# A change to a kernel

A Trainium2 kernel in raw Bass. Each change is traced through the code before it is run; then its result is given, and at the end why.

## The inputs

From the reference program:

~~~python
D_MODEL = 2048
BATCH = 1
SEQ = 256
DEPTH = 1
CHUNK = 64
N_META = 16
N_HEADS = 32
N_KV_HEADS = 8
HEAD_DIM = 64
GQA_GROUP = N_HEADS // N_KV_HEADS
WINDOW = 128
WINDOW_CHUNKS = WINDOW // CHUNK
N_BUCKETS = 32
MAX_DISTANCE = 128
SSD_EXPAND = 2
D_INNER = SSD_EXPAND * D_MODEL
SSD_HEAD_DIM = 64
SSD_HEADS = D_INNER // SSD_HEAD_DIM
SSD_GROUPS = 8
HEADS_PER_GROUP = SSD_HEADS // SSD_GROUPS
D_STATE = 128
CONV_WIDTH = 4
D_FF = 4 * D_MODEL
LN_EPS = 1e-5
RMS_EPS = 1e-5
ALPHA = (2 * DEPTH) ** 0.25
BETA = (8 * DEPTH) ** -0.25
NEG_INF = -1e30
Q_DIM = N_HEADS * HEAD_DIM
KV_DIM = N_KV_HEADS * HEAD_DIM
BC_DIM = SSD_GROUPS * D_STATE
XBC_DIM = D_INNER + 2 * BC_DIM
SPLIT_SIZES = (D_MODEL, D_MODEL, Q_DIM, KV_DIM, KV_DIM, D_INNER, XBC_DIM, SSD_HEADS)
SPLIT_POINTS = [int(v) for v in np.cumsum(SPLIT_SIZES)[:-1]]
IN_DIM = int(sum(SPLIT_SIZES))
V_START = SPLIT_POINTS[3]
V_END = SPLIT_POINTS[4]
kernel_name = "hybrid_swa_sink_ssd_sqrelu_deepnorm_meta"
~~~

The reference program's inputs, by name, type and shape:

~~~text
x: float32 [1, 256, 2048]
meta_tokens: float32 [16, 2048]
rel_bias: float32 [32, 32]
ln_in_g: float32 [2048]
ln_in_b: float32 [2048]
w_in: float32 [1, 2048, 17472]
b_in: float32 [1, 17472]
conv_w: float32 [1, 4, 6144]
conv_b: float32 [1, 6144]
dt_bias: float32 [1, 64]
a_log: float32 [1, 64]
d_skip: float32 [1, 64]
ssd_norm_w: float32 [1, 4096]
attn_sinks: float32 [1, 32]
w_attn_br: float32 [1, 2048, 2048]
w_ssd_br: float32 [1, 4096, 2048]
w_out: float32 [1, 2048, 2048]
ln1_g: float32 [1, 2048]
ln1_b: float32 [1, 2048]
w_up: float32 [1, 2048, 8192]
w_down: float32 [1, 8192, 2048]
ln2_g: float32 [1, 2048]
ln2_b: float32 [1, 2048]
~~~

## The kernel

This version passes the check below. Parts that the changes do not touch are left out, as marked.

~~~python
from contextlib import ExitStack
import numpy as np
import concourse.bass as bass
from concourse import mybir
F32 = mybir.dt.float32
F32R = mybir.dt.float32r
ALU = mybir.AluOpType
ACT = mybir.ActivationFunctionType
AXX = mybir.AxisListType.X
P = 128
D = 2048
SEQ = 256
META = 16
NTOK = META + SEQ
KT = D // P
HEADS, KVH, HD = 32, 8, 64
DIN = 4096
GROUPS = 8
EPG = 8
SH = 64
DFF = 8192
UT = 32
EPS = 1e-5
ALPHA = 2.0 ** 0.25
TAB = 416
KEYS0 = META + P
SCW = KEYS0 + 2 * P
NEG = -1e30
C_K, C_DT, C_V, C_QG, C_F1, C_PA, C_SSD, C_F2, C_PB, C_WO = 0, 4, 5, 9, 41, 47, 63, 143, 153, 185
C_UP = (201, 265)
C_DN = (233, 297)
CHUNKS = 329
T_K, T_DT, T_V, T_QG, T_F1, T_PA, T_SSD, T_F2, T_PB, T_WO = 0, 4, 5, 9, 41, 47, 63, 127, 137, 153
T_UP = (161, 201)
T_DN = (193, 233)
O_LNG, O_LNB, O_L1G, O_L1B, O_BQ, O_BK, O_BG, O_BX, O_CB, O_CW, O_NW, O_BV = (
    0, 16, 32, 48, 64, 80, 84, 116, 164, 212, 404, 436)
NCOL = 440
R_SINK, R_BDT, R_DTB, R_ALOG, R_DSK = 0, 32, 96, 160, 224
NROW = 288
def build(nc, w, x, meta, consts, onehot, relb, cols, rows, bz, lnrows, out):
    table = nc.dram_tensor("rel_table", (P, HEADS, TAB), F32, kind="Internal").ap()
    gates = nc.dram_tensor("gate_rows", (32, P, SEQ), F32, kind="Internal").ap()
    mixa = nc.dram_tensor("mix_a_rows", (16, P, SEQ), F32, kind="Internal").ap()
    base = -(-nc.sbuf_base // 128) * 128
    def place(name, shape, dt, at):
        size = 4 * int(np.prod(shape[1:]))
        assert base + at + size <= nc.sbuf_top, name
        return nc.alloc_sbuf_tensor_at(name, shape, dt, offset=base + at)
    raw = place("raw", [P, 4, 2048], F32, 0)
    whi = place("whi", [P, 4, 1024], F32R, 32768)
    wlo = place("wlo", [P, 4, 1024], F32R, 49152)
    H = place("H", [P, KT, 2, NTOK], F32R, 65536)
    U = place("U", [P, UT, 2, SEQ], F32R, 100352)
    at = 165888
    cm = place("cm", [P, 4, P], F32, at)
    col = place("col", [P, NCOL], F32, at + 2048)
    row = place("row", [P, NROW], F32, at + 3808)
    dt = place("dt", [P, 3, SH], F32, at + 4960)
    dta = place("dta", [P, 3, SH], F32, at + 5728)
    ea = place("ea", [P, 2, SH], F32, at + 6496)
    dtdec = place("dtdec", [P, 2, SH], F32, at + 7008)
    etot = place("etot", [P, SH], F32, at + 7520)
    mv = place("mv", [P, 3, 2], F32, at + 7776)
    rstd = place("rstd", [P, 4], F32, at + 7808)
    stats = place("stats", [P, 3, 4, 6], F32, at + 7840)
    mhalf = place("mhalf", [P, 2], F32, at + 8128)
    tiny = place("tiny", [P, 32], F32, at + 8160)
    tmp = place("tmp", [P, 2, SEQ], F32, at + 8288)
    F = at + 10368
    ident, tri_incl, tri_after, ones = (cm[:, i, :] for i in range(4))
    xt = place("xt", [P, 3, D], F32, F)
    lt = place("lt", [P, 2, NTOK], F32, F + 24576)
    oh = place("oh", [32, TAB], F32, F + 26752)
    rb = place("rb", [32, HEADS], F32, F + 28416)
    tt = place("tt", [32, TAB], F32, F + 28544)
    dtT = place("dtT", [SH, NTOK], F32, F + 30208)
    dtw = place("dtw", [P, 6, 192], F32, F + 32768)
    V = place("V", [P, 3, 512], F32, F)
    K = place("K", [P, 4, NTOK], F32, F + 6144)
    qcur = place("qcur", [P, 2, SEQ], F32, F + 10496)
    vcur = place("vcur", [P, 4, P], F32, F + 12544)
    bias = place("bias", [P, 2, 2, SCW], F32, F + 15168)
    S = place("S", [P, 2, SCW], F32, F + 21824)
    ptb = place("ptb", [P, 2, 384], F32, F + 25152)
    ptm = place("ptm", [META, 2, P], F32, F + 28224)
    smx = place("smx", [P, 2, 16], F32, F + 30272)
    VT = place("VT", [P, 4, NTOK], F32, F + 37376)
    kcur = place("kcur", [P, SCW], F32, F + 41728)
    gin = place("gin", [P, 2, SEQ], F32, F + 45056)
    xtok = place("xtok", [P, 3, 512], F32, F)
    btok = place("btok", [P, 2, P], F32, F + 6144)
    bc = place("bc", [P, 2, NTOK], F32, F + 7168)
    z = place("z", [P, 2, 2, 512], F32, F + 9344)
    pre = place("pre", [P, 2, NTOK + 3], F32, F + 17536)
    post = place("post", [P, 2, NTOK], F32, F + 19744)
    M = place("M", [P, 2, EPG, P], F32, F + 21920)
    dta2 = place("dta2", [P, 2, 2, SH], F32R, F + 49664)
    tri_r = place("tri_r", [P, P], F32R, F + 50688)
    R = [U[:, 28 + 2 * i:30 + 2 * i, :, :].rearrange("p a b n -> p (a b n)") for i in range(2)]
    cbm = place("cbm", [P, 2, P], F32, F + 30112)
    xdt = place("xdt", [P, 2, 512], F32, F + 31136)
    xs = place("xs", [P, 512], F32, F + 35232)
    st = place("st", [P, 2, 512], F32, F + 37280)
    yo = place("yo", [P, 512], F32, F + 41376)
    y = place("y", [P, 2, 512], F32, F + 43424)
    bzr = place("bzr", [P, 512], F32, F + 47520)
    res = place("res", [P, 2, D], F32, F)
    gb = place("gb", [P, 2, D], F32, F + 16384)
    gin2 = place("gin2", [P, 2, SEQ], F32, F + 32768)
    mixin2 = place("mixin2", [P, 2, SEQ], F32, F + 34816)
    lt1 = place("lt1", [P, 2, SEQ], F32, F + 36864)
    outt = place("outt", [P, 2, D], F32, F + 32768)
    ctx = ExitStack()
    with ctx:
        main = [ctx.enter_context(nc.psum_tensor(f"main{i}", [P, 512], F32)) for i in range(4)]
        X01 = ctx.enter_context(nc.psum_tensor("X01", [P, 1024], F32))
        X2 = ctx.enter_context(nc.psum_tensor("X2", [P, 512], F32))
        X3 = ctx.enter_context(nc.psum_tensor("X3", [P, 512], F32))
        def sem(name):
            return ctx.enter_context(nc.semaphore(name))
        chunk_loaded = [sem(f"chunk_loaded{i}") for i in range(4)]
        hi_ready = sem("hi_ready")
        lo_ready = sem("lo_ready")
        pe_halves = sem("pe_halves")
        first_tile = sem("first_tile")
        half_out = sem("half_out")
        bank_free = sem("bank_free")
        x_loaded = [sem(f"x_loaded{i}") for i in range(3)]
        const_loaded = sem("const_loaded")
        buckets_loaded = sem("buckets_loaded")
        table_stored = [sem(f"table_stored{i}") for i in range(4)]
        ln_stats = sem("ln_stats")
        ln_variance = sem("ln_variance")
        ln_rstd = sem("ln_rstd")
        ln_normed = sem("ln_normed")
        ln_turned = sem("ln_turned")
        ln_affine = sem("ln_affine")
        ln_hi = sem("ln_hi")
        ln_lo = sem("ln_lo")
        fills = sem("fills")
        table_made = sem("table_made")
        table_copied = sem("table_copied")
        dt_turned = sem("dt_turned")
        dt_steps = sem("dt_steps")
        dt_biased = sem("dt_biased")
        dt_exps = sem("dt_exps")
        dt_sums = sem("dt_sums")
        dt_factors = sem("dt_factors")
        values_again = sem("values_again")
        bias_loaded = [sem(f"bias_loaded{i}") for i in range(2)]
        value_turned = sem("value_turned")
        value_ready = sem("value_ready")
        kv_current = sem("kv_current")
        gate_stored = [sem(f"gate_stored{i}") for i in range(2)]
        scores_made = sem("scores_made")
        scores_biased = sem("scores_biased")
        scores_max = sem("scores_max")
        max_negated = sem("max_negated")
        probs_exp = sem("probs_exp")
        probs_denominator = sem("probs_denominator")
        probs_ready = sem("probs_ready")
        probs_turned = sem("probs_turned")
        turned_copied = sem("turned_copied")
        turned_meta_copied = sem("turned_meta_copied")
        heads_out = sem("heads_out")
        attention_hi = sem("attention_hi")
        attention_lo = sem("attention_lo")
        gate_loaded = [sem(f"gate_loaded{i}") for i in range(2)]
        gate_sigmoid = sem("gate_sigmoid")
        mix_gated = sem("mix_gated")
        mix_ready = sem("mix_ready")
        mix_stored = [sem(f"mix_stored{i}") for i in range(2)]
        bz_loaded = sem("bz_loaded")
        z_silu = sem("z_silu")
        pad_zeroed = sem("pad_zeroed")
        convolved = sem("convolved")
        conv_silu = sem("conv_silu")
        ssd_turned = sem("ssd_turned")
        ssd_turned_copied = sem("ssd_turned_copied")
        decay_rows_ready = sem("decay_rows_ready")
        state_input = sem("state_input")
        x_times_dt = sem("x_times_dt")
        x_times_skip = sem("x_times_skip")
        cb_made = sem("cb_made")
        log_decays_made = sem("log_decays_made")
        state_sums = sem("state_sums")
        state_read = sem("state_read")
        block_out = sem("block_out")
        cb_masked = sem("cb_masked")
        decays_exp = sem("decays_exp")
        decays_cb = sem("decays_cb")
        state_ready = sem("state_ready")
        state_out = sem("state_out")
        y_summed = sem("y_summed")
        y_gated = sem("y_gated")
        y_squares = sem("y_squares")
        y_normed = sem("y_normed")
        y_turned = sem("y_turned")
        ssd_hi = sem("ssd_hi")
# ... lines 201 to 216 left out
        def _(sp):
# ... lines 218 to 222 left out
            def load(s, slot):
                sp.wait_ge(lo_ready, 2 * s - 6)
                sp.dma_start(raw[:, slot, :], w[s]).then_inc(chunk_loaded[slot], 16)
# ... lines 226 to 229 left out
                def part(q0, q1, c0, key0, n, shift):
                    src = bass.AP(table.tensor, 2 * hp * TAB + q0 * (HEADS * TAB - 1) + shift + key0,
                                  [[HEADS * TAB - 1, q1 - q0], [TAB, 2], [1, n]])
                    sp.dma_start(b[q0:q1, :, c0:c0 + n], src).then_inc(bias_loaded[buf], 16)
# ... lines 234 to 241 left out
            sp.wait_ge(table_stored[0], 16)
            sp.wait_ge(fills, 4)
            for hp in range(2):
                load_bias(hp, hp, False)
# ... lines 246 to 263 left out
        def _(pe):
            def hi(h, a, b):
                return whi[:, h % 4, a:b]
            def lo(h, a, b):
                return wlo[:, h % 4, a:b]
# ... lines 269 to 313 left out
            def tokens_of(k, part, tok):
                if source[0] == "H":
                    return H[:, k, part, 0:META] if tok == 0 else H[:, k, part, META + (tok - 1) * P:META + tok * P]
                return U[:, k, part, (tok - 1) * P:tok * P]
# ... lines 318 to 322 left out
            u_high = lambda k: U[:, k, 0, :]
            ln_banks = (X01[:, 0:512], X01[:, 512:1024], X2[:, :], X3[:, :])
            def turn_input(k):
                if k >= 4:
                    pe.wait_ge(ln_affine, k - 3)
                bank = ln_banks[k % 4]
                pe.transpose(bank[:, 0:META], xt[0:META, 0, k * P:(k + 1) * P], ident[0:META, 0:META])
                pe.transpose(bank[:, META:META + P], xt[:, 1, k * P:(k + 1) * P], ident)
                pe.transpose(bank[:, META + P:NTOK], xt[:, 2, k * P:(k + 1) * P], ident).then_inc(ln_turned, 1)
# ... lines 332 to 382 left out
            def turn_value(m):
                pe.wait_ge(bank_free, T_V + m + 1)
                if m > 0:
                    pe.wait_ge(value_ready, m)
                pe.transpose(X3[0:META, 0:P], VT[:, m, 0:META], ident)
                pe.transpose(X3[:, P:2 * P], VT[:, m, META:META + P], ident)
                pe.transpose(X3[:, 2 * P:3 * P], VT[:, m, META + P:NTOK], ident).then_inc(value_turned, 1)
            for c in range(4):
                pe.wait_ge(bank_free, T_V + c - 3)
# ... lines 392 to 400 left out
            def dt_decays():
                pe.wait_ge(dt_steps, 21)
                pe.matmul(X2[:, 0:SH], tri_incl, dta[:, 1, :], start=True, stop=True)
                pe.matmul(X2[:, SH:2 * SH], tri_incl, dta[:, 2, :], start=True, stop=True)
                pe.matmul(X2[0:META, 2 * SH:3 * SH], cm[0:META, 2, 0:META], dta[0:META, 0, :],
                          start=True, stop=True)
                pe.matmul(X2[:, 3 * SH:4 * SH], tri_after, dta[:, 1, :], start=True, stop=True)
                pe.matmul(X2[:, 4 * SH:5 * SH], ones, dta[:, 1, :], start=True, stop=True).then_inc(dt_sums, 1)
            def first(n):
                return isinstance(n, int) and n == 0
            def scores(hp, qbuf, kvc):
                pe.wait_ge(bank_free, 2 * hp + T_QG + 1)
                pe.wait_ge(kv_current, kvc)
                if not first(hp):
                    pe.wait_ge(scores_biased, 2 * hp)
# ... lines 416 to 423 left out
            def turn_probs(n, b, out):
                pe.wait_ge(probs_ready, 2 * n + 2)
                if not first(n):
                    pe.wait_ge(turned_copied, n)
                    pe.wait_ge(turned_meta_copied, n)
                if not (isinstance(n, int) and n < 3):
                    pe.wait_ge(attention_lo, out)
                pe.transpose(X01[:, 512:640], S[:, b, META:KEYS0], ident)
                pe.transpose(X01[:, 640:768], S[:, b, KEYS0:KEYS0 + P], ident)
                pe.transpose(X01[:, 768:896], S[:, b, KEYS0 + P:SCW], ident)
                pe.transpose(X3[0:META, SEQ:SEQ + P], S[:, b, 0:META], ident).then_inc(probs_turned, 1)
            def pair_out(hp, kvc):
                pe.wait_ge(turned_copied, 2 * hp + 2)
                pe.wait_ge(turned_meta_copied, 2 * hp + 2)
                pe.wait_ge(kv_current, kvc)
                if not first(hp):
                    pe.wait_ge(attention_lo, hp)
                for q0, seg, src, a, start, stop in ((0, 0, ptm, 0, True, False), (0, 1, ptb, 0, False, True),
                                                     (P, 3, ptb, P, True, False), (P, 2, ptb, SEQ, False, True)):
                    n = META if seg == 0 else P
                    for par in range(2):
                        p0 = 64 * par
                        m = pe.matmul(X3[p0:p0 + 64, q0:q0 + P], vcur[0:n, seg, p0:p0 + 64],
                                      src[0:n, par, a:a + P], start=start, stop=stop)
                m.then_inc(heads_out, 2)
            def attention(it, c, steps_of):
                if c % 2 == 1 and steps_of(c - 1):
                    scores(4 * it + c // 2, (c // 2) % 2, 2 * it + 1)
                if steps_of(c - 3):
                    turn_probs(8 * it + c - 3, (c - 3) % 2, 4 * it + (c - 3) // 2 - c % 2)
                if c % 2 == 1 and steps_of(c - 5):
                    pair_out(4 * it + (c - 5) // 2, 2 * it + 2 if c >= 5 else 2 * it)
            def qg_steps(it, steps_of):
                for c in range(8):
                    pe.wait_ge(bank_free, 8 * it + T_QG + c - 3)
                    feature_tile(8 * it + C_QG + c, (C_QG + c) % 4, main[(T_QG + c) % 4], h_all, h_hi)
                    attention(it, c, steps_of)
                    if isinstance(it, int) and c == 0:
                        turn_value(3)
                        dt_decays()
# ... lines 464 to 472 left out
            with pe.Fori(0, 4) as it:
                for c in range(4):
                    pe.wait_ge(bank_free, 4 * it + T_PA + c - 3)
                    feature_tile(4 * it + C_PA + c, (C_PA + c) % 4, main[(T_PA + c) % 4], u_all, u_high, k0=16)
            def turn_x(n_turn, n_act, src, cols_=3):
                pe.wait_ge(conv_silu, n_act)
                if not (isinstance(n_turn, int) and n_turn == 1):
                    pe.wait_ge(ssd_turned_copied, n_turn - 1)
                pe.transpose(X3[0:META, 0:P], src[:, 0:META], ident)
                m = pe.transpose(X3[:, P:2 * P], src[:, META:META + P], ident)
                if cols_ == 3:
                    m = pe.transpose(X3[:, 2 * P:3 * P], src[:, META + P:NTOK], ident)
                m.then_inc(ssd_turned, 1)
            def log_decays():
                for i in range(2):
                    o = X01[:, i * 512:(i + 1) * 512]
                    pe.matmul(o, tri_r[:, :], R[0][:, i * 512:(i + 1) * 512], start=True, stop=False)
                    m = pe.matmul(o, tri_r[:, :], R[1][:, i * 512:(i + 1) * 512], start=False, stop=True)
                m.then_inc(log_decays_made, 1)
            def ssd_side(g, c, prev):
                if c == 0 and prev is not None:
                    turn_x(5 * prev + 5, 6 * prev + 6, post[:, 1, :])
                if c == 1 and prev is not None:
                    pe.wait_ge(ssd_turned_copied, 5 * prev + 5)
                    for t in range(2):
                        m = pe.matmul(X3[:, t * P:(t + 1) * P], bc[:, 0, META + t * P:META + (t + 1) * P],
                                      bc[:, 1, META + t * P:META + (t + 1) * P], start=True, stop=True)
                    m.then_inc(cb_made, 1)
# ... lines 501 to 506 left out
                if c == 2 and prev is not None:
# ... lines 508 to 513 left out
                    pe.matmul(X2[:, :], btok[:, 1, :], xs[:, :], start=True, stop=True).then_inc(state_sums, 1)
                    pe.matmul(X3[:, :], bc[:, 1, META:META + P], st[:, 0, :], start=True,
                              stop=True).then_inc(state_read, 1)
                if c in (3, 4) and prev is not None:
# ... lines 518 to 528 left out
                    if t == 0:
                        pe.wait_ge(state_out, 2 * prev + 1)
                        pe.matmul(X3[:, :], bc[:, 1, META + P:NTOK], st[:, 1, :], start=True,
                                  stop=True).then_inc(state_read, 1)
                if c == 5 and g is not None:
                    if prev is not None:
                        pe.wait_ge(state_out, 2 * prev + 2)
                    turn_x(5 * g + 1, 6 * g + 1, bc[:, 0, :], cols_=2)
                if c in (6, 7) and prev is not None:
                    t = c - 6
# ... lines 539 to 591 left out
            def turn_rows(k):
                pe.wait_ge(ln_normed, 3 + 2 * (k // 4) + 2)
                if k >= 4:
                    pe.wait_ge(ln_affine, KT + k - 3)
                for t in range(2):
                    m = pe.transpose(ln_banks[k % 4][:, t * P:(t + 1) * P], res[:, t, k * P:(k + 1) * P], ident)
                m.then_inc(ln_turned, 1)
# ... lines 599 to 601 left out
                def up_steps(it, c0=0):
                    for c in range(c0, 4):
                        pe.wait_ge(bank_free, 4 * it + T_UP[f] + c - 3)
                        feature_tile(4 * it + C_UP[f] + c, (C_UP[f] + c) % 4, main[(T_UP[f] + c) % 4], h_all, h_hi)
# ... lines 606 to 609 left out
                def down_steps(it):
                    for c in range(16):
                        sb = c // 8
                        if c % 8 == 0:
                            pe.wait_ge(bank_free, 4 * it + T_DN[f] + 2 * sb - 2)
                        if c < 8:
                            pe.wait_ge(u_lo, 32 * f + 4 * c + 4)
                        banks = (main[(T_DN[f] + 2 * sb) % 4], main[(T_DN[f] + 2 * sb + 1) % 4])
                        if c % 8 == 7:
                            last_chunk(16 * it + C_DN[f] + c, (C_DN[f] + c) % 4, banks, 7)
                        else:
                            token_chunk(16 * it + C_DN[f] + c, (C_DN[f] + c) % 4, banks, (1, 2), c % 8, 8)
                with pe.Fori(0, 2) as it:
                    down_steps(it)
                source[0] = "H"
        @block.scalar
        def _(act):
            def split_hi(s, cm4, count):
                for h in range(2):
                    if h == 0:
                        act.wait_ge(chunk_loaded[cm4], 16 * count)
                    if not (isinstance(s, int) and s < 2):
                        act.wait_ge(pe_halves, 2 * s + h - 3)
                    act.activation(whi[:, (2 * cm4 + h) % 4, :], raw[:, cm4, h * 1024:(h + 1) * 1024],
                                   ACT.Copy).then_inc(hi_ready, 1)
            def split_static(s):
                split_hi(s, s % 4, s // 4 + 1)
            act.dma_start(cm[:, :, :], consts).then_inc(const_loaded, 16)
            act.dma_start(col[:, :], cols).then_inc(const_loaded, 16)
            act.dma_start(row[:, :], rows.partition_broadcast(P)).then_inc(const_loaded, 16)
            act.dma_start(oh[:, :], onehot).then_inc(buckets_loaded, 16)
            act.dma_start(rb[:, :], relb).then_inc(buckets_loaded, 16)
            split_static(0)
            act.wait_ge(const_loaded, 48)
            ln_banks = (X01[:, 0:512], X01[:, 512:1024], X2[:, :], X3[:, :])
            split_static(1)
            for k in range(KT):
                act.wait_ge(ln_turned, k + 1)
                if k >= 2:
                    act.wait_ge(ln_lo, k - 1)
                gain, off = col[:, O_LNG + k:O_LNG + k + 1], col[:, O_LNB + k:O_LNB + k + 1]
                if k % 2 == 1:
                    act.activation(H[:, k, 0, :], ln_banks[k % 4][:, 0:NTOK], ACT.Identity, bias=off, scale=gain)
                act.activation(lt[:, k % 2, :], ln_banks[k % 4][:, 0:NTOK], ACT.Identity, bias=off,
                               scale=gain).then_inc(ln_affine, 1)
            split_static(2)
            split_static(3)
            act.wait_ge(table_made, 1)
            act.activation(tt[:, :], X01[0:32, 0:TAB], ACT.Copy).then_inc(table_copied, 1)
            act.wait_ge(table_copied, 1)
            def store_table(i):
                h0, h1 = 8 * i, 8 * i + 8
                act.dma_start(table[:, h0:h1, :].rearrange("q h n -> h q n"),
                              tt[h0:h1, :].unsqueeze(1).broadcast_to([8, P, TAB])).then_inc(table_stored[i], 16)
            store_table(0)
            def copy_value(m):
                act.wait_ge(value_turned, m + 1)
                act.activation(V[0:META, 0, m * P:(m + 1) * P], X3[0:META, 0:P], ACT.Copy)
                act.activation(V[:, 1:3, m * P:(m + 1) * P], X3[:, P:3 * P], ACT.Copy).then_inc(value_ready, 1)
            for s in range(3, C_QG):
                split_static(s + 1)
                if s in (C_DT, C_V + 1, C_V + 3):
                    store_table((C_DT, C_V + 1, C_V + 3).index(s) + 1)
                if s > C_V + 1:
                    copy_value(s - C_V - 2)
                if s == C_V + 1:
                    act.wait_ge(dt_steps, 4)
                    act.activation(dtw[:, 1, :], dtw[:, 2, :], ACT.Exp, scale=-1.0).then_inc(dt_exps, 1)
                    act.activation(dtw[:, 5, 0:SH], row[:, R_ALOG:R_ALOG + SH], ACT.Exp).then_inc(dt_exps, 1)
            def attention(it, c, steps_of):
                if c < 2 and isinstance(it, int) and it == 0:
                    copy_value(2 + c)
                if c == 1 and isinstance(it, int) and it == 0:
                    act.wait_ge(dt_sums, 1)
                    act.activation(ea[:, :, :], X2[:, 0:2 * SH], ACT.Exp).then_inc(dt_exps, 1)
                    act.activation(dtdec[0:META, 0, :], X2[0:META, 2 * SH:3 * SH], ACT.Exp).then_inc(dt_exps, 1)
                    act.activation(dtdec[:, 1, :], X2[:, 3 * SH:4 * SH], ACT.Exp).then_inc(dt_exps, 1)
                    act.activation(etot[:, :], X2[:, 4 * SH:5 * SH], ACT.Exp).then_inc(dt_exps, 2)
                if steps_of(c - 5) and (c - 5) % 2 == 1:
                    hp = 4 * it + (c - 6) // 2
                    act.wait_ge(heads_out, 2 * hp + 2)
                    act.activation(U[:, bass.ds(hp + 16, 1), 0, :], X3[:, 0:SEQ].unsqueeze(1),
                                   ACT.Copy).then_inc(attention_hi, 1)
                if steps_of(c - 4):
                    n, b = 8 * it + c - 4, (c - 4) % 2
                    act.wait_ge(probs_turned, n + 1)
                    if not (isinstance(n, int) and n < 2):
                        act.wait_ge(heads_out, n - c % 2)
                    act.activation(ptb[:, b, :], X01[:, 512:896], ACT.Copy).then_inc(turned_copied, 1)
                if steps_of(c - 2):
                    n, b = 8 * it + c - 2, (c - 2) % 2
                    m = smx[:, b, :]
                    act.wait_ge(max_negated, n + 1)
                    act.activation(S[:, b, 0:KEYS0], S[:, b, 0:KEYS0], ACT.Exp, bias=m[:, 2:3],
                                   accum_out=m[:, 4:5]).then_inc(probs_exp, 1)
                    act.activation(S[:, b, KEYS0:SCW], S[:, b, KEYS0:SCW], ACT.Exp, bias=m[:, 3:4],
                                   accum_out=m[:, 5:6]).then_inc(probs_exp, 1)
                    act.activation(m[:, 6:8], m[:, 2:4], ACT.Exp,
                                   bias=row[:, bass.ds(R_SINK + n, 1)]).then_inc(probs_exp, 1)
            def qg_steps(it, first, steps_of):
                for c in range(8):
                    s = 8 * it + C_QG + c
                    split_hi(s + 1, (C_QG + c + 1) % 4, 2 * it + (C_QG + c + 1) // 4 + 1)
                    if c % 2 == 0 and not (first and c == 0):
                        gp = 4 * it + c // 2 - 1
                        act.wait_ge(bank_free, 8 * it + T_QG + c)
                        act.dma_start(gates[gp], tmp[:, 1, :]).then_inc(gate_stored[1], 16)
# ... lines 717 to 731 left out
            def store_gate(gp, buf):
                act.wait_ge(bank_free, (T_F1 + gp - 16 if gp < 22 else T_F2 + gp - 22) + 1)
                act.dma_start(gates[gp], tmp[:, buf, :]).then_inc(gate_stored[buf], 16)
# ... lines 735 to 747 left out
            def load_gate(j, b):
                act.dma_start(gin[:, b, :], gates[j]).then_inc(gate_loaded[b], 16)
            def pa_steps(it, first=False, last=False):
                for c in range(4):
# ... lines 752 to 767 left out
                    else:
                        act.wait_ge(mix_stored[c % 2], 16 * (2 * it + c // 2))
                    act.activation(tmp[:, c % 2, :], main[(T_PA + c) % 4][:, SEQ:512], ACT.Copy).then_inc(half_out, 1)
            load_gate(0, 0)
            pa_steps(0, first=True)
# ... lines 773 to 775 left out
            def silu_tile(n, i):
                act.wait_ge(convolved, 5 * n + 5)
                v = bc[:, i, :] if i < 2 else post[:, i % 2, :]
                act.activation(v, v, ACT.Silu).then_inc(conv_silu, 1)
            def copy_turned(n, i):
                act.wait_ge(ssd_turned, n + 1)
                if i == 0:
                    act.activation(btok[0:META, 0, :], X3[0:META, 0:P], ACT.Copy)
                    act.activation(btok[:, 1, :], X3[:, P:2 * P], ACT.Copy).then_inc(ssd_turned_copied, 1)
                else:
                    j = i - 1
                    act.activation(xtok[0:META, 0, j * P:(j + 1) * P], X3[0:META, 0:P], ACT.Copy)
                    act.activation(xtok[:, 1:3, j * P:(j + 1) * P], X3[:, P:3 * P],
                                   ACT.Copy).then_inc(ssd_turned_copied, 1)
            def ssd_side(g, c, prev, zb):
                if prev is not None:
# ... lines 792 to 817 left out
                if prev is not None and c in (8, 9):
                    for j in (2 * c - 16, 2 * c - 15):
                        act.wait_ge(y_turned, 2 * prev + 2)
                        act.activation(U[:, bass.ds(4 * prev + j, 1), 0, :],
                                       X01[:, j * SEQ:(j + 1) * SEQ].unsqueeze(1), ACT.Copy,
                                       scale=col[:, bass.ds(O_NW + 4 * prev + j, 1)]).then_inc(ssd_hi, 1)
            def ssd_steps(g, prev, gp, it2, first=False):
# ... lines 825 to 857 left out
            def load_mix(j, b):
                act.dma_start(gin2[:, b, :], gates[16 + j]).then_inc(gate_loaded[b], 16)
                act.dma_start(mixin2[:, b, :], mixa[j]).then_inc(gate_loaded[b], 16)
            def pb_steps(it, first=False, last=False):
                for c in range(8):
# ... lines 863 to 879 left out
                    else:
# ... lines 881 to 885 left out
                        act.activation(tmp[:, b, :], main[(T_PB + c // 2) % 4][:, SEQ:512],
                                       ACT.Copy).then_inc(half_out, 1)
            def finish_mix(j, b, more):
                act.wait_ge(mix_ready, 16 + j + 1)
                act.activation(H[:, bass.ds(j, 1), 0, META:NTOK], tmp[:, b, :].unsqueeze(1),
                               ACT.Copy).then_inc(mix_hi, 1)
                if more:
                    load_mix(j + 2, b)
# ... lines 894 to 916 left out
            for f in range(2):
                def up_steps(it, first):
                    for c in range(4):
# ... lines 920 to 926 left out
                        act.activation(tmp[:, c % 2, :], main[(T_UP[f] + c) % 4][:, SEQ:512],
                                       ACT.Copy).then_inc(half_out, 1)
                        act.wait_ge(u_squared, j + 1)
                        act.activation(U[:, bass.ds(4 * it + c, 1), 0, :], tmp[:, c % 2, :].unsqueeze(1),
                                       ACT.Copy).then_inc(u_hi, 1)
                if f == 0:
                    up_steps(0, True)
# ... lines 934 to 948 left out
            for t in range(2):
                act.wait_ge(ln_rstd, 5 + t)
                act.wait_ge(out_gained, 1 + 2 * t)
                act.activation(outt[:, t, 1024:D], outt[:, t, 1024:D], ACT.Copy,
                               scale=rstd[:, t:t + 1]).then_inc(out_scaled, 1)
            for t in range(2):
                act.wait_ge(out_biased, t + 1)
                act.dma_start(out[t * P:(t + 1) * P, 0:1024], outt[:, t, 0:1024]).then_inc(out_stored[0], 16)
            act.wait_ge(out_stored[0], 32)
        @block.vector
        def _(ve):
            def split_lo(s, cm4, halves=(0, 1)):
                for h in halves:
                    ve.wait_ge(hi_ready, 2 * s + h + 1)
                    ve.tensor_tensor(wlo[:, (2 * cm4 + h) % 4, :], raw[:, cm4, h * 1024:(h + 1) * 1024],
                                     whi[:, (2 * cm4 + h) % 4, :].bitcast(F32), ALU.subtract).then_inc(lo_ready, 1)
            n_of = (META, P, P)
            def row_stats(i):
                n = n_of[i]
                ve.wait_ge(x_loaded[i], 16)
                for q in range(4):
                    ve.bn_stats(stats[0:n, i, q, :], xt[0:n, i, q * 512:(q + 1) * 512]).then_inc(ln_stats, 1)
                ve.wait_ge(ln_stats, 5 * i + 4)
                ve.bn_aggr(mv[0:n, i, :], stats[0:n, i, :, :].rearrange("p a b -> p (a b)")).then_inc(ln_stats, 1)
                ve.wait_ge(ln_stats, 5 * i + 5)
                ve.tensor_scalar(rstd[0:n, i:i + 1], mv[0:n, i, 1:2], EPS, None, ALU.add).then_inc(ln_variance, 1)
            def row_norm(i):
                n = n_of[i]
                ve.wait_ge(ln_rstd, i + 1)
                ve.tensor_scalar(xt[0:n, i, :], xt[0:n, i, :], mv[0:n, i, 0:1], rstd[0:n, i:i + 1], ALU.subtract,
                                 ALU.mult).then_inc(ln_normed, 1)
            row_stats(0)
            row_norm(0)
            row_stats(1)
            row_stats(2)
            row_norm(1)
            row_norm(2)
            def input_block(k):
                ve.wait_ge(ln_affine, k + 1)
                if k % 2 == 0:
                    ve.tensor_copy(H[:, k, 0, :], lt[:, k % 2, :]).then_inc(ln_hi, 1)
                    ve.wait_ge(ln_hi, k // 2 + 1)
                ve.tensor_tensor(H[:, k, 1, :], lt[:, k % 2, :], H[:, k, 0, :].bitcast(F32),
                                 ALU.subtract).then_inc(ln_lo, 1)
            split_lo(0, 0, (0,))
            for k in range(0, 4):
                input_block(k)
            split_lo(0, 0, (1,))
            split_lo(1, 1, (0,))
            for k in range(4, 8):
                input_block(k)
            split_lo(1, 1, (1,))
            for k in range(8, KT):
                input_block(k)
            split_lo(2, 2)
            split_lo(3, 3)
            for s in range(0, C_QG):
                if s > 2:
                    split_lo(s + 1, (s + 1) % 4)
                if s < C_DT:
                    ve.wait_ge(pe_halves, 2 * s + 2)
                    ve.tensor_scalar(K[:, s, :], main[(T_K + s) % 4][:, 0:NTOK], col[:, O_BK + s:O_BK + s + 1], None,
                                     ALU.add).then_inc(bank_free, 1)
                if s == C_DT:
                    ve.wait_ge(pe_halves, 2 * C_DT + 2)
                    ve.tensor_copy(dtT[:, :], main[T_DT % 4][0:SH, 0:NTOK]).then_inc(bank_free, 1)
                if s == C_V + 1:
                    dt_chain = [0]
                    def link(i):
                        dt_chain[0] += 1
                        i.then_inc(dt_steps, 1)
                        ve.wait_ge(dt_steps, dt_chain[0])
                    xr, e, ab, r, q2, al = (dtw[:, i, :] for i in range(6))
                    r3 = lambda a: a.rearrange("p (t h) -> p t h", t=3)
                    link(ve.memset(xr, 0.0))
                    ve.wait_ge(dt_turned, 1)
                    ve.tensor_tensor(r3(xr)[0:META, 0, :], X2[0:META, 0:SH], row[0:META, R_BDT:R_BDT + SH],
                                     ALU.add).then_inc(dt_biased, 1)
                    ve.tensor_tensor(r3(xr)[:, 1:3, :], X2[:, SH:3 * SH].rearrange("p (t h) -> p t h", t=2),
                                     row[:, R_BDT:R_BDT + SH].unsqueeze(1).broadcast_to([P, 2, SH]),
                                     ALU.add).then_inc(dt_biased, 1)
                    ve.wait_ge(dt_biased, 2)
                    link(ve.tensor_tensor(r3(xr), r3(xr), row[:, R_DTB:R_DTB + SH].unsqueeze(1).broadcast_to([P, 3, SH]),
                                          ALU.add))
                    link(ve.tensor_scalar(ab, xr, 0.0, 2.0, ALU.max, ALU.mult))
                    link(ve.tensor_tensor(ab, ab, xr, ALU.subtract))
                if s == C_V + 2:
                    ve.wait_ge(dt_exps, 2)
                    link(ve.tensor_scalar(r, e, 2.0, None, ALU.add))
                    link(ve.reciprocal(r, r))
                    link(ve.tensor_tensor(e, e, r, ALU.mult))
                    link(ve.tensor_tensor(q2, e, e, ALU.mult))
                if s == C_V + 3:
                    link(ve.tensor_scalar(r, q2, 1.0 / 17, None, ALU.mult))
                    for d in (15, 13, 11, 9, 7, 5, 3):
                        link(ve.scalar_tensor_tensor(out=r, in0=r, scalar=1.0 / d, in1=q2, op0=ALU.add, op1=ALU.mult))
                    link(ve.scalar_tensor_tensor(out=r, in0=r, scalar=1.0, in1=e, op0=ALU.add, op1=ALU.mult))
                    link(ve.tensor_scalar(xr, xr, 0.0, None, ALU.max))
                    link(ve.scalar_tensor_tensor(out=dt[:, :, :], in0=r3(r), scalar=2.0, in1=r3(xr), op0=ALU.mult,
                                                 op1=ALU.add))
                    link(ve.tensor_tensor(dta[:, :, :], dt[:, :, :], dtw[:, 5, 0:SH].unsqueeze(1).broadcast_to([P, 3, SH]),
                                          ALU.mult))
                    link(ve.tensor_scalar(dta[:, :, :], dta[:, :, :], -1.0, None, ALU.mult))
                    assert dt_chain[0] == 21, dt_chain
                if s >= C_V:
# ... lines 1054 to 1057 left out
            def attention(it, c, steps_of):
                if steps_of(c - 5) and (c - 5) % 2 == 1:
                    hp = 4 * it + (c - 6) // 2
                    ve.wait_ge(attention_hi, hp + 1)
                    u = U[:, bass.ds(hp + 16, 1), :, :]
                    ve.tensor_tensor(u[:, :, 1, :], X3[:, 0:SEQ].unsqueeze(1), u[:, :, 0, :].bitcast(F32),
                                     ALU.subtract).then_inc(attention_lo, 1)
                if steps_of(c - 4):
                    n, b = 8 * it + c - 4, (c - 4) % 2
                    ve.wait_ge(probs_turned, n + 1)
                    if isinstance(n, int) and n == 0:
                        for i in range(1, 4):
                            ve.wait_ge(table_stored[i], 16)
                    ve.tensor_copy(ptm[:, b, :], X3[0:META, SEQ:SEQ + P]).then_inc(turned_meta_copied, 1)
                if steps_of(c - 2):
                    n, b = 8 * it + c - 2, (c - 2) % 2
# ... lines 1074 to 1109 left out
            def gate_tile(c, T, h0):
                ve.wait_ge(half_out, h0 + c + 1)
                ve.tensor_tensor(tmp[:, c % 2, :], main[(T + c) % 4][:, 0:SEQ], tmp[:, c % 2, :],
                                 ALU.add).then_inc(bank_free, 1)
# ... lines 1114 to 1164 left out
            def ssd_side(g, c, prev, zb):
                if prev is None:
                    return
                if c == 2:
                    ve.wait_ge(cb_made, prev + 1)
                    ve.tensor_tensor(cbm[:, :, :], X3[:, 0:2 * P].rearrange("p (t l) -> p t l", t=2),
                                     tri_incl.unsqueeze(1).broadcast_to([P, 2, P]), ALU.mult).then_inc(cb_masked, 1)
                    ve.wait_ge(state_sums, 2 * prev + 1)
# ... lines 1173 to 1177 left out
                if c == 3:
# ... lines 1179 to 1182 left out
                    ve.wait_ge(state_read, 2 * prev + 1)
                    ve.tensor_tensor(h3(yo[:, :]), h3(X3[:, :]), hb(ea[:, 0, bass.ds(8 * prev, 8)], P),
                                     ALU.mult).then_inc(state_out, 1)
                    ve.wait_ge(state_ready, 3 * prev + 2)
# ... lines 1187 to 1190 left out
                if c in (4, 5):
# ... lines 1192 to 1195 left out
                    if t == 0:
                        ve.wait_ge(y_summed, 2 * prev + 1)
                        ve.wait_ge(state_read, 2 * prev + 2)
                        ve.tensor_tensor(h3(yo[:, :]), h3(X3[:, :]), hb(ea[:, 1, bass.ds(8 * prev, 8)], P),
                                         ALU.mult).then_inc(state_out, 1)
                if c in (8, 9):
# ... lines 1202 to 1231 left out
            def finish_mix(j, b):
                ve.wait_ge(mix_hi, j + 1)
                hh = H[:, bass.ds(j, 1), :, META:NTOK]
                ve.tensor_tensor(hh[:, :, 1, :], tmp[:, b, :].unsqueeze(1), hh[:, :, 0, :].bitcast(F32),
                                 ALU.subtract).then_inc(mix_lo, 1)
# ... lines 1237 to 1256 left out
            def row_moments(seen, a, b):
                ve.wait_ge(ln_stats, seen)
                for t in range(a, b):
                    ve.bn_aggr(mv[:, t, :], stats[:, t, :, :].rearrange("p a b -> p (a b)")).then_inc(ln_stats, 1)
                ve.wait_ge(ln_stats, seen + b - a)
                ve.tensor_scalar(rstd[:, a:b], mv[:, a:b, 1], EPS, None, ALU.add).then_inc(ln_variance, 1)
# ... lines 1263 to 1281 left out
            def norm_columns(q):
                for t in range(2):
                    r_ = res[:, t, q * 512:(q + 1) * 512]
                    ve.tensor_scalar(r_, r_, mv[:, t, 0:1], rstd[:, t:t + 1], ALU.subtract,
                                     ALU.mult).then_inc(ln_normed, 1)
# ... lines 1287 to 1334 left out
                                    ve.wait_ge(pe_halves, 2 * (16 * it + C_DN[f] + c) + 2)
                                n = 4 * it + T_DN[f] + 2 * (c // 8) + t
                                r_ = res[:, t, bass.ds(1024 * it + 512 * (c // 8), 512)]
                                ve.tensor_tensor(r_, main[(T_DN[f] + 2 * (c // 8) + t) % 4][:, :], r_,
                                                 ALU.add).then_inc(bank_free, 1)
                                ve.wait_ge(bank_free, n + 1)
                                if f == 1:
                                    ve.bn_stats(stats[:, t, bass.ds(2 * it + c // 8, 1), :].rearrange("p a b -> p (a b)"),
                                                r_).then_inc(ln_stats, 1)
                                if last and c == 15:
                                    row_moments(32 + 2 * t, t, t + 1)
                                    if t == 0:
                                        gain_piece(0, 1)
                def gain_piece(t, h):
                    q = slice(h * 1024, h * 1024 + 1024)
                    ve.scalar_tensor_tensor(out=outt[:, t, q], in0=res[:, t, q], scalar=mv[:, t, 0:1], in1=gb[:, 0, q],
                                            op0=ALU.subtract, op1=ALU.mult).then_inc(out_gained, 1)
                def bias_piece(t, n):
                    ve.wait_ge(ln_rstd, 5 + t)
                    ve.wait_ge(out_gained, n)
                    ve.scalar_tensor_tensor(out=outt[:, t, 0:1024], in0=outt[:, t, 0:1024], scalar=rstd[:, t:t + 1],
                                            in1=gb[:, 1, 0:1024], op0=ALU.mult, op1=ALU.add).then_inc(out_biased, 1)
                if f == 0:
                    with ve.Fori(0, 2) as it:
                        down_steps(it)
                else:
                    ve.wait_ge(ln_rows_loaded, 96)
                    down_steps(0)
                    down_steps(1, True)
            gain_piece(0, 0)
            gain_piece(1, 1)
            bias_piece(0, 2)
            gain_piece(1, 0)
            bias_piece(1, 4)
        @block.gpsimd
        def _(pool):
            pool.memset(mhalf[:, 0:1], -0.5).then_inc(fills, 1)
            pool.memset(mhalf[:, 1:2], EPS).then_inc(fills, 1)
            pool.wait_ge(fills, 2)
            def inv_sqrt(k, a, b, n=P):
                pool.wait_ge(ln_variance, k + 1)
                pool.tensor_tensor(rstd[0:n, a:b], rstd[0:n, a:b], mhalf[0:n, 0:1].broadcast_to([n, b - a]),
                                   ALU.pow).then_inc(ln_rstd, 1)
            for i in range(3):
                inv_sqrt(i, i, i + 1, META if i == 0 else P)
            pool.wait_ge(ln_turned, KT)
            pool.memset(bias[:, 0, :, :], NEG).then_inc(fills, 1)
            pool.memset(bias[:, 1, :, :], NEG).then_inc(fills, 1)
            def keys(it, first):
                if first:
                    pool.wait_ge(bank_free, T_K + 4)
                else:
                    pool.wait_ge(scores_made, 8 * it)
                k_ = K[:, bass.ds(it, 1), :].rearrange("p a n -> p (a n)")
                pool.tensor_copy(kcur[:, 0:KEYS0], k_[:, 0:KEYS0])
                pool.tensor_copy(kcur[:, KEYS0:KEYS0 + META], k_[:, 0:META])
                pool.tensor_copy(kcur[:, KEYS0 + META:SCW], k_[:, 2 * META:NTOK]).then_inc(kv_current, 1)
            def values(it, first):
                if not first:
                    pool.wait_ge(heads_out, 8 * it)
                pool.tensor_copy(vcur[0:META, 0, :], V[0:META, 0, bass.ds(128 * it, 128)])
                pool.tensor_copy(vcur[:, 1:3, :], V[:, 1:3, bass.ds(128 * it, 128)])
                pool.tensor_copy(vcur[:, 3, :], V[:, 1, bass.ds(128 * it, 128)]).then_inc(values_again, 1)
                pool.wait_ge(values_again, it + 1)
                pool.tensor_copy(vcur[0:META, 3, :], vcur[0:META, 0, :]).then_inc(kv_current, 1)
            def normalise(it, c):
                n, b = 8 * it + c - 2, (c - 2) % 2
                m = smx[:, b, :]
                pool.wait_ge(probs_denominator, 2 * n + 2)
                pool.tensor_tensor(S[:, b, 0:KEYS0], S[:, b, 0:KEYS0], m[:, 10:11].broadcast_to([P, KEYS0]),
                                   ALU.mult).then_inc(probs_ready, 1)
                pool.tensor_tensor(S[:, b, KEYS0:SCW], S[:, b, KEYS0:SCW], m[:, 11:12].broadcast_to([P, SCW - KEYS0]),
                                   ALU.mult).then_inc(probs_ready, 1)
            keys(0, True)
            pool.wait_ge(value_ready, 4)
            values(0, True)
            for c in range(2, 8):
                normalise(0, c)
            with pool.Fori(1, 4) as it:
                normalise(it, 0)
                keys(it, False)
                normalise(it, 1)
                normalise(it, 2)
                normalise(it, 3)
                values(it, False)
                for c in range(4, 8):
                    normalise(it, c)
            normalise(4, 0)
            normalise(4, 1)
            hb = lambda a, n: a.unsqueeze(2).broadcast_to([n, EPG, 64])
            h3 = lambda a: a.rearrange("p (h d) -> p h d", h=EPG)
            def decay_rows(prev, t):
                for i in range(2):
                    part = dta2[:, i, t, bass.ds(8 * prev, 8)].bitcast(F32)
                    pool.tensor_tensor(R[i].rearrange("p (h l) -> p h l", h=EPG),
                                       part.unsqueeze(2).broadcast_to([P, EPG, P]),
                                       tri_incl.unsqueeze(1).broadcast_to([P, EPG, P]), ALU.mult).then_inc(decay_rows_ready, 1)
            def ssd_group(prev, zb):
                hs = bass.ds(8 * prev, 8)
                if not isinstance(prev, int) or prev > 0:
                    pool.wait_ge(log_decays_made, 2 * prev)
                else:
                    pool.wait_ge(mix_ready, 16)
                decay_rows(prev, 0)
                pool.wait_ge(ssd_turned_copied, 5 * prev + 5)
                pool.tensor_tensor(h3(xs[0:META, :]), h3(xtok[0:META, 0, :]), hb(dtdec[0:META, 0, hs], META),
                                   ALU.mult).then_inc(state_input, 1)
                pool.tensor_tensor(h3(xdt[:, 0, :]), h3(xtok[:, 1, :]), hb(dt[:, 1, hs], P),
                                   ALU.mult).then_inc(x_times_dt, 1)
                pool.wait_ge(state_sums, 2 * prev + 1)
                pool.tensor_tensor(h3(xs[:, :]), h3(xtok[:, 1, :]), hb(dtdec[:, 1, hs], P),
                                   ALU.mult).then_inc(state_input, 1)
                pool.wait_ge(log_decays_made, 2 * prev + 1)
# ... lines 1448 to 1478 left out
            def link(i):
                n[0] += 1
                i.then_inc(residual_steps, 1)
                pool.wait_ge(residual_steps, n[0])
# ... lines 1483 to 1504 left out
def bucket_table():
    r = np.arange(TAB) - (NTOK - 1)
    n = np.abs(r)
    nf = np.maximum(n, 1).astype(np.float32)
    large = 8 + (np.log(nf / np.float32(8)) / np.float32(np.log(16.0)) * np.float32(8)).astype(np.int32)
    b = np.where(r > 0, 16, 0) + np.where(n < 8, n, np.minimum(large, 15))
    return (b[None, :] == np.arange(32)[:, None]).astype(np.float32)
def kernel(**inputs):
# ... lines 1513 to 1516 left out
    O = {"ga": 0, "gs": 2048, "q": 4096, "k": 6144, "v": 6656, "z": 7168, "x": 11264, "B": 15360, "C": 16384, "dt": 17408}
    order = [4 * (2 * m + par) + g for m in range(4) for g in range(4) for par in range(2)]
    qcols = np.concatenate([np.arange(h * 64, h * 64 + 64) for h in order])
    def feat(mat):
        return mat.reshape(16, P, P).transpose(1, 0, 2).reshape(P, 2048)
    def toks(mat):
        return mat.reshape(4, P, 512).transpose(1, 0, 2).reshape(P, 2048)
    stream = np.empty((CHUNKS, P, 2048), np.float32)
    i = [0]
    def put(c):
        stream[i[0]] = c
        i[0] += 1
    def put_toks(mat, n):
        for c in range(n):
            put(toks(mat[c * 512:(c + 1) * 512]))
# ... lines 1532 to 1572 left out
    def col(v, n):
        return v.reshape(n, P).T
    def xbc(v):
        out = []
        for g in range(GROUPS):
            out.append(v[..., 4096 + P * g:4096 + P * (g + 1)])
            out.append(v[..., 5120 + P * g:5120 + P * (g + 1)])
            out += [v[..., 512 * g + P * j:512 * g + P * (j + 1)] for j in range(4)]
        return np.stack(out, 0)
# ... lines 1582 to 1597 left out
    data, args = {}, []
    for name, v in arrays.items():
        v = np.ascontiguousarray(v)
        data[f"in_{name}"] = v
        args.append(nc.dram_tensor(f"in_{name}", v.shape, F32, kind="ExternalInput").ap())
    args.append(nc.dram_tensor("out_0", (SEQ, D), F32, kind="ExternalOutput").ap())
# ... lines 1604 to 1607 left out
~~~

## The check

Each version is built for the chip and then run in the instruction-level simulator with its race detector on. The run must end, and the outputs must be finite and agree with the reference within bounds. A version can fail by a data race, a semaphore race, a deadlock, NaN or inf, wrong values, a read of memory that it has not written, or a refusal by the build. The simulator fills memory that was never written with NaN and refuses most reads of bytes that still belong to an earlier tile.

## Change 1, to the kernel above

~~~diff
--- before.py
+++ after.py
@@ -76,8 +76,8 @@
     tt = place("tt", [32, TAB], F32, F + 28544)
     dtT = place("dtT", [SH, NTOK], F32, F + 30208)
     dtw = place("dtw", [P, 6, 192], F32, F + 32768)
-    V = place("V", [P, 3, 512], F32, F)
-    K = place("K", [P, 4, NTOK], F32, F + 6144)
+    V = place("V", [P, 4, 512], F32, F)
+    K = place("K", [P, 4, NTOK], F32, F + 43328)
     qcur = place("qcur", [P, 2, SEQ], F32, F + 10496)
     vcur = place("vcur", [P, 4, P], F32, F + 12544)
     bias = place("bias", [P, 2, 2, SCW], F32, F + 15168)
@@ -147,8 +147,8 @@
         dt_exps = sem("dt_exps")
         dt_sums = sem("dt_sums")
         dt_factors = sem("dt_factors")
-        values_again = sem("values_again")
         bias_loaded = [sem(f"bias_loaded{i}") for i in range(2)]
+        values_zeroed = sem("values_zeroed")
         value_turned = sem("value_turned")
         value_ready = sem("value_ready")
         kv_current = sem("kv_current")
@@ -664,8 +664,12 @@
             store_table(0)
             def copy_value(m):
                 act.wait_ge(value_turned, m + 1)
-                act.activation(V[0:META, 0, m * P:(m + 1) * P], X3[0:META, 0:P], ACT.Copy)
-                act.activation(V[:, 1:3, m * P:(m + 1) * P], X3[:, P:3 * P], ACT.Copy).then_inc(value_ready, 1)
+                cols_ = slice(m * P, (m + 1) * P)
+                act.activation(V[0:META, 0, cols_], X3[0:META, 0:P], ACT.Copy)
+                act.activation(V[0:META, 3, cols_], X3[0:META, 0:P], ACT.Copy)
+                act.activation(V[64:P, 3, cols_], X3[64:P, P:2 * P], ACT.Copy)
+                act.activation(V[:, 1:3, cols_], X3[:, P:3 * P], ACT.Copy).then_inc(value_ready, 1)
+            act.wait_ge(values_zeroed, 1)
             for s in range(3, C_QG):
                 split_static(s + 1)
                 if s in (C_DT, C_V + 1, C_V + 3):
@@ -1002,6 +1006,7 @@
                 input_block(k)
             split_lo(2, 2)
             split_lo(3, 3)
+            ve.memset(V[0:64, 3, :], 0.0).then_inc(values_zeroed, 1)
             for s in range(0, C_QG):
                 if s > 2:
                     split_lo(s + 1, (s + 1) % 4)
@@ -1393,10 +1398,7 @@
                 if not first:
                     pool.wait_ge(heads_out, 8 * it)
                 pool.tensor_copy(vcur[0:META, 0, :], V[0:META, 0, bass.ds(128 * it, 128)])
-                pool.tensor_copy(vcur[:, 1:3, :], V[:, 1:3, bass.ds(128 * it, 128)])
-                pool.tensor_copy(vcur[:, 3, :], V[:, 1, bass.ds(128 * it, 128)]).then_inc(values_again, 1)
-                pool.wait_ge(values_again, it + 1)
-                pool.tensor_copy(vcur[0:META, 3, :], vcur[0:META, 0, :]).then_inc(kv_current, 1)
+                pool.tensor_copy(vcur[:, 1:4, :], V[:, 1:4, bass.ds(128 * it, 128)]).then_inc(kv_current, 1)
             def normalise(it, c):
                 n, b = 8 * it + c - 2, (c - 2) % 2
                 m = smx[:, b, :]
~~~

### Trace

1. The hunks in order.
 - Placement: `V` grows from 3 to 4 rows, F to F+8192. `K` moves from F+6144 to F+43328.
 - Semaphores: `values_again` goes and `values_zeroed` comes.
 - Scalar: `copy_value` gains two copies into `V[..., 3, ...]`, on partitions 0:16 and 64:128, from X3. A wait on `values_zeroed` stands before the `s` loop.
 - Vector: a memset of `V[0:64, 3, :]` after `split_lo(3, 3)`.
 - Pool: `values` becomes two copies, the second covering rows 1 to 3. The copy of V row 1, the wait on `values_again` and the meta overwrite go.

2. Bytes. V is 4*512*4 = 8192, so it ends at F+8192; `qcur` starts at F+10496, so nothing of the attention phase is hit. K is 4*272*4 = 4352, so F+43328 to F+47680. `kcur` is 400*4 = 1600 from F+41728, ending exactly at F+43328. VT ends at F+41728 and `dtw` at F+37376. `dta2` starts at F+49664. The end of K lies below `tri_r` (to F+51200), which `place` already accepts. K now overlaps three later buffers: `gin` (F+45056 to F+47104), `y` and `yo`, and `bzr` (from F+47520, 160 bytes).

3. Row 3 of V lies over `xt[:, 0, :]` (F to F+8192). Can the memset overtake a reader of xt? The last readers are the transposes in `turn_input`. The vector engine passed `ve.wait_ge(ln_affine, k + 1)` up to k = 15, and each `ln_affine` follows `act.wait_ge(ln_turned, k + 1)`. All 16 transpose sets are done. `row_norm(0)`, the earlier writer on the same engine, has its result consumed in that same chain. Closed.

4. Does the new scalar wait deadlock? It needs the memset. The memset sits behind `split_lo(3, 3)`, which needs `hi_ready` 8. That comes from `split_static(3)`, which the scalar engine issues before `act.wait_ge(table_made, 1)` and so before the new wait. The earlier vector waits need only `ln_affine` and `hi_ready` of still earlier scalar instructions. The memset itself precedes every `pe_halves` and `bank_free` exchange of the vector loop. There is no cycle, and one increment meets a threshold of 1, so no other increment can satisfy it.

5. Who writes row 3 before the pool reads it? For m = 0, columns 0:128: partitions 0:16 get X3[0:16, 0:128], 64:128 get X3[64:128, 128:256], and 16:64 keep the memset zero. The same holds for m = 1, 2, 3. Partitions 0:16 are written by both engines, memset then copy, ordered by `values_zeroed`. The whole row is defined. `pool.wait_ge(value_ready, 4)` follows the fourth `copy_value`, whose increment is on its last activation. ScalarE is strict FIFO, and the PSUM page places completion increments on the engine instruction itself, so the increment on the last activation covers the earlier copies of the same call. The memset reaches the pool transitively through the scalar wait.

6. PSUM. The extra reads of X3 lie between `value_turned` m+1 and `value_ready`. The next `turn_value` has `pe.wait_ge(value_ready, m)`, so the tensor engine does not write the bank meanwhile. The reads are fp32 at partitions 0 and 64, starts equal to their outputs', and legal for ScalarE. The memset covers 64 partitions of SBUF.

7. Values. Old `vcur[:, 3, :]` held meta in 0:16 and tokens 16 to 127 in 16:128. The new one holds meta, zeros for tokens 16 to 63, and tokens 64 to 127. Are tokens 16 to 63 ever weighted? Segment 3 serves queries 128 to 255 (`q0 = P`), with `ptb` columns 128:256, the probabilities of S at KEYS0 to KEYS0+128. `keys` puts meta in the first 16 of these and K from index 32, token 16, after them. Tokens 0 to 15 are thus absent for those queries in the passing kernel. A plain distance window of 128 would need tokens near 1 to 15 for query 128, so it would not allow that. With CHUNK = 64 and WINDOW_CHUNKS = 2, query chunk 2 sees chunks 1 and 2, and chunk 3 sees 2 and 3; chunk 0 is wholly masked. The mask is the `NEG` fill of `bias`, with exp giving exactly 0. The body of `load_bias` is left out, but the dropped tokens show the same window. Zero times zero equals zero times a finite value, so the product is unchanged.

8. The removed wait in `values`. `values_again` ordered the read of `vcur[0:META, 0, :]` and the overwrite of row 3 after the earlier copies. Neither remains. The two copies left write disjoint rows, 0 and 1:4, and neither reads vcur. Each Q7 core runs its share of the first before the second, and the second completes only when all eight have finished, so `kv_current` covers both. Counts: keys gives 1 and values 1 per trip, so `2 * it + 2` still holds: 2 at it = 0, 4 at it = 1, 8 at it = 3. The guard against pair_out reads, `pool.wait_ge(heads_out, 8 * it)`, stays.

9. K's life. It is written for s = 0..3 by the vector engine and read in `keys`, first after `bank_free` T_K+4 = 4, last at it = 3. Before that, nothing printed uses F+43328 onward. Its first later tenant on the scalar queue is `load_gate(0, 0)`. The last `keys` gives `kv_current` 7; PE `scores` waits for it; `scores_made` leads through the max to `max_negated`, which scalar `attention` waits for in trip 3 before `load_gate`. The gate DMA is therefore ordered after the read.

10. `bzr`. Its load is in lines left out. It shares 160 bytes with K[:, 3], formerly free bytes, so a load issued before `keys(3)` would race. Being a per-group row of the SSD phase (512 columns beside `z`), it is expected after attention, but the printed lines do not show it. `y` and `yo` are written in `ssd_side`, after attention.

11. Old K bytes. F+6144 to F+8192 now hold V row 3, read last by `values(3)`, giving `kv_current` 8. `btok` is written on the scalar queue after it waited for `heads_out` of pairs that required 8. `bc` belongs to the vector engine's SSD phase; its `attention_hi` waits for those pairs give the same order. Closed as far as shown.

12. Weighing. No fault is found in the printed lines. The riskiest new access is K over `gin` and `bzr`; `act.wait_ge(max_negated, n + 1)` closes it for `gin`, while `bzr` rests on a left-out line. The zeroed rows 16:64 are closed by the window. The forecast is that the version passes.

Verdict before the run: it passes the check (chance of passing: 86 in 100).

### Result

The version passed the check.

## Why change 1 passed

A near version failed with a data race:

~~~text
RaceCondition: Serialization hazard (Pool instruction with Q7 core 4 reading SBUF partitions 64-79 then Pool instruction with Q7 core 0 reading SBUF partitions 64-79): the earlier instruction is Pool instruction #18 and engine Pool is only synchronized with Pool instructions through #13 when the current instruction issues; two Q7 cores both reading, or both writing, the same 16 SBUF partitions at the same time can corrupt data and hang the Pool engine (seen on trn2 hardware). Make the Pool engine wait for the earlier instruction's completion before it issues the current one.
Earlier instruction:
[cut]
~~~

From that version to this one (the hunks that bear on the fault; 2 others are left out):

~~~diff
--- before.py
+++ after.py
@@ -77,6 +77,6 @@
     dtT = place("dtT", [SH, NTOK], F32, F + 30208)
     dtw = place("dtw", [P, 6, 192], F32, F + 32768)
-    V = place("V", [P, 3, 512], F32, F)
-    K = place("K", [P, 4, NTOK], F32, F + 6144)
+    V = place("V", [P, 4, 512], F32, F)
+    K = place("K", [P, 4, NTOK], F32, F + 43328)
     qcur = place("qcur", [P, 2, SEQ], F32, F + 10496)
     vcur = place("vcur", [P, 4, P], F32, F + 12544)
@@ -664,6 +665,10 @@
             def copy_value(m):
                 act.wait_ge(value_turned, m + 1)
-                act.activation(V[0:META, 0, m * P:(m + 1) * P], X3[0:META, 0:P], ACT.Copy)
-                act.activation(V[:, 1:3, m * P:(m + 1) * P], X3[:, P:3 * P], ACT.Copy).then_inc(value_ready, 1)
+                cols_ = slice(m * P, (m + 1) * P)
+                act.activation(V[0:META, 0, cols_], X3[0:META, 0:P], ACT.Copy)
+                act.activation(V[0:META, 3, cols_], X3[0:META, 0:P], ACT.Copy)
+                act.activation(V[64:P, 3, cols_], X3[64:P, P:2 * P], ACT.Copy)
+                act.activation(V[:, 1:3, cols_], X3[:, P:3 * P], ACT.Copy).then_inc(value_ready, 1)
+            act.wait_ge(values_zeroed, 1)
             for s in range(3, C_QG):
                 split_static(s + 1)
@@ -1002,4 +1007,5 @@
             split_lo(2, 2)
             split_lo(3, 3)
+            ve.memset(V[0:64, 3, :], 0.0).then_inc(values_zeroed, 1)
             for s in range(0, C_QG):
                 if s > 2:
@@ -1395,7 +1399,5 @@
                     pool.wait_ge(heads_out, 8 * it)
                 pool.tensor_copy(vcur[0:META, 0, :], V[0:META, 0, bass.ds(128 * it, 128)])
-                pool.tensor_copy(vcur[:, 1:3, :], V[:, 1:3, bass.ds(128 * it, 128)])
-                pool.tensor_copy(vcur[0:META, 3, :], V[0:META, 0, bass.ds(128 * it, 128)])
-                pool.tensor_copy(vcur[64:P, 3, :], V[64:P, 1, bass.ds(128 * it, 128)]).then_inc(kv_current, 1)
+                pool.tensor_copy(vcur[:, 1:4, :], V[:, 1:4, bass.ds(128 * it, 128)]).then_inc(kv_current, 1)
             def normalise(it, c):
                 n, b = 8 * it + c - 2, (c - 2) % 2
~~~

The easiest place to break was row 3 of `vcur`, which needs meta values in partitions 0:16 and tokens 64 to 127 in 64:128. A copy for the upper half alone would start at partition 64, and the message counts cores from the operand's start: core 0 then reads 64-79, the partitions core 4 reads in a copy that starts at 0.

The near version had that copy: `pool.tensor_copy(vcur[64:P, 3, :], V[64:P, 1, bass.ds(128 * it, 128)])`. The earlier party, Pool instruction #18, is likely `vcur[:, 1:3, :]`; the message is cut before naming it. No wait stood between them.

Here both copies in `values` start at partition 0, the second being `pool.tensor_copy(vcur[:, 1:4, :], V[:, 1:4, bass.ds(128 * it, 128)])`, so core k meets the same 16 partitions each time. The partition-64 start moves to the scalar engine, `act.activation(V[64:P, 3, cols_], X3[64:P, P:2 * P], ACT.Copy)`, which has no Q7 cores. Zeros come from `ve.memset(V[0:64, 3, :], 0.0).then_inc(values_zeroed, 1)`, ordered by `act.wait_ge(values_zeroed, 1)`; `pool.wait_ge(value_ready, 4)` closes the chain. The rule comes from the message. The Trainium skill (GPSIMD Engine Reference) adds that consecutive Pool instructions are no barrier between cores.

On a chip. No chip run of this version is shown, and a pass in the simulator leaves that open.

The trace in hindsight. The forecast was right. Step 8 came closest to the deciding point: disjoint rows, same core order. It never asked which core reads which partitions, nor noted that both copies start at partition 0, so the hazard of the near version was passed over.

Step 2 is false in "K now overlaps three later buffers": F+43328 to F+47680 meets `gin`, `yo` (96 bytes), `y`, `bzr` (160 bytes) and `outt`, which is five. `outt` was never examined; it is used at the very end.

Step 4 is too narrow in "need only `ln_affine` and `hi_ready`": the earlier vector waits also include `x_loaded`, `ln_stats`, `ln_rstd` and `ln_hi`. None of these depends on the new scalar wait, so the conclusion of no cycle stands.

Steps 7, 9, 10 and 11 rest partly on left-out lines: the body of `load_bias`, the scores and max path, the load of `bzr`, and the writers of `bc`. The run showed no race over `bzr` and no wrong value from the zeroed tokens 16 to 63.

To carry over. When Pool copies are split, merged or moved, list the start partition of each operand and map the Q7 cores from it. Two Pool instructions without a wait or an explicit drain between them should not have different cores both reading, or both writing, the same 16 partitions.
